# Gated long-convolution and local-attention block with MLP over two sequences

A Trainium2 kernel in Tile, and a series of changes to it. Each change is traced through the code, then its result is given.

The kernel runs one block over two sequences of 1024 and 512 positions, with features on partitions. `stream` walks a list of units: it loads weights two units ahead, splits them into high and low float32r parts one unit ahead, and `mm3` sums three products into a PSUM tile. Side generators for the filter, attention, convolution and norms are interleaved by `pump`, which keeps a modelled clock, and counters such as `S.wait` hold a generator back until its inputs have been issued. Most work tiles share the tag `g` with 36 slots, and Tile derives the semaphores from the tile accesses. The Activation engine follows code order throughout, and PE and DVE do so during the opening norm and modulation.

## The inputs

The reference program's inputs, by name, type and shape:

~~~text
x_prompt: float32 [1, 1024, 1024]
x_sample: float32 [1, 512, 1024]
c_prompt: float32 [1, 1024]
c_sample: float32 [1, 1024]
rel_bias: float32 [32, 12]
ada_w: float32 [1, 1024, 6144]
ada_b: float32 [1, 6144]
norm1_g: float32 [1, 1024]
w_in: float32 [1, 1024, 6656]
conv_w: float32 [1, 3, 2304]
conv_b: float32 [1, 2304]
filt_w1: float32 [1, 33, 64]
filt_b1: float32 [1, 64]
filt_w2: float32 [1, 64, 64]
filt_b2: float32 [1, 64]
filt_w3: float32 [1, 64, 64]
filt_b3: float32 [1, 64]
filt_freq: float32 [1, 64]
filt_w_out: float32 [1, 64, 1536]
hyena_d: float32 [1, 768]
q_norm_g: float32 [1, 12, 64]
k_norm_g: float32 [1, 12, 64]
w_hy_br: float32 [1, 768, 1024]
w_at_br: float32 [1, 256, 1024]
w_out: float32 [1, 1024, 1024]
norm2_g: float32 [1, 1024]
w_up: float32 [1, 1024, 4096]
w_down: float32 [1, 4096, 1024]
~~~

## The kernel

This version passes the check below. Parts that the changes do not touch are left out, as marked.

~~~python
import math
from contextlib import ExitStack
import numpy as np
import concourse.bacc as bacc
import concourse.bass as bass
import concourse.tile as tile
from concourse import mybir
from concourse.bass_utils import run_bass_kernel_spmd
F32 = mybir.dt.float32
F32R = mybir.dt.float32r
AF = mybir.ActivationFunctionType
ALU = mybir.AluOpType
AX = mybir.AxisListType
D = 1024
LA, LB = 1024, 512
DH = 768
NB, HEADS = 32, 12
EPS = 1e-6
MASK = -1e30
P16 = 16
LN_EXP, TRIG, SIGMOID = "natural_log_exp_and_others", "trig_and_small", "sigmoid_and_others"
MAGIC = 12582912.0
TWO_PI = 2.0 * math.pi
PI_C1 = 6.28125
PI_C2 = float(np.float32(TWO_PI - PI_C1))
PI_LIM = 3.1415925
BIAS = ((1, 191, 1, 384), (4, 255, 1, 512), (16, 127, 2, 256), (16, 127, 4, 256))
# ... lines 28 to 47 left out
def _filter_consts(L):
    Q = 2 * L // 32
    J = Q // 4
# ... lines 51 to 84 left out
def _stage2(L):
    N = 2 * L
    Q = N // 32
# ... lines 88 to 163 left out
def _cols(v, n):
    return np.asarray(v).reshape(n, 128).T
def _layout(i):
# ... lines 167 to 172 left out
    a["ada"] = i["ada_w"][0][:, 2048:].T.reshape(32, 128, D)
    def tiles(w, kt):
        n = w.shape[1] // 128
        return w.reshape(kt, 128, n, 128).transpose(2, 1, 0, 3).reshape(n, 128, kt * 128)
    a["ada1"] = i["ada_w"][0][:, :2048].reshape(4, 2, 128, 2, 4, 256).transpose(4, 0, 2, 1, 3, 5).reshape(4, 4, 128, 1024)
    w = i["w_in"][0]
    z = tiles(w[:, :2304], 8)
    order = [m for c in range(6) for m in (6 + c, 12 + c, c)]
    a["w_z"] = z[order]
    qk = tiles(w[:, 2304:2304 + 1536], 8)
    a["w_qk"] = qk[[m for g in range(3) for m in (2 * g, 2 * g + 1, 6 + 2 * g, 7 + 2 * g)]]
    v = w[:, 3840:4608].reshape(2, 4, 128, 3, 256)
    a["w_v"] = v.transpose(3, 0, 2, 1, 4).reshape(6, 128, 1024)
    g = tiles(w[:, 4608:], 8)
    a["w_g"] = g[[m for c in range(8) for m in (c, 8 + c)]]
    a["w_hy"] = tiles(i["w_hy_br"][0], 6)
    t = tiles(i["w_at_br"][0].reshape(2, 2, 64, D).transpose(1, 0, 2, 3).reshape(256, D), 2)
    a["w_at"] = t.reshape(2, 4, 128, 256).transpose(0, 2, 1, 3).reshape(2, 128, 1024)
    a["w_o"] = tiles(i["w_out"][0], 8)
    a["w_up"] = tiles(i["w_up"][0], 8)
    wd = i["w_down"][0].reshape(8, 4, 128, 4, 2, 128)
    a["w_dn"] = wd.transpose(0, 3, 2, 4, 1, 5).reshape(32, 128, 1024)
    cw = i["conv_w"][0].reshape(3, 18, 128)[:, order]
    cb = i["conv_b"][0].reshape(18, 128)[order]
    def dup(x):
        return np.concatenate([x, x])[:, None]
# ... lines 199 to 225 left out
    def __init__(self, gen):
        self.gen, self.ready, self.done = gen, 0.0, False
class Unit:
    def __init__(self, chunks, body, ratio=0.5, before=None, after=None):
        self.chunks, self.body, self.ratio, self.before, self.after = chunks, body, ratio, before, after
        self.pool = False
MM = 0.216
RZA = 1.0
RQA = 0.7
RGA = 0.6
RQB = 0.4
RZB = 0.4
RGB = 0.4
RMA = 0.5
RMB = 0.2
LMLP = 4.0
LTAP = 1.2
LRS = 2.0
LSM = 2.5
LEX = 2.0
LPT = 2.0
LADA = 4.0
LRB = 2.5
WT = 2
# ... lines 250 to 252 left out
WMID = 1
WA = 2
CAP = 8.0
CPM = 1000
LLD = 8.0
LY = 6.0
LSI = 0.5
ADAU = 0
G8 = 8
YAU = 12
O6 = 4
GP = 36
POOL = ("qkvB",)
ORD = ((0, 0), (1, 0), (1, 1), (0, 1), (1, 2), (0, 2))
def _program(ctx, tc, d, outs):
    nc = tc.nc
    cp = ctx.enter_context(tc.tile_pool(name="cp", bufs=1))
    wp = ctx.enter_context(tc.tile_pool(name="wp", bufs=2))
    gp = ctx.enter_context(tc.tile_pool(name="gp", bufs=GP))
    sp = ctx.enter_context(tc.tile_pool(name="sp", bufs=4))
    pp_mm = ctx.enter_context(tc.tile_pool(name="pmm", bufs=2, space=bass.MemoryType.PSUM))
    pp_s = ctx.enter_context(tc.tile_pool(name="ps", bufs=4, space=bass.MemoryType.PSUM))
    dp = ctx.enter_context(tc.tile_pool(name="dp", bufs=1, space=bass.MemoryType.DRAM))
    V, A, T, G_ = nc.vector, nc.scalar, nc.tensor, nc.gpsimd
# ... lines 277 to 279 left out
    def tagged(name, gen):
        while True:
            old, phase[0] = phase[0], name
            try:
                c = next(gen)
            except StopIteration:
                return
            finally:
                phase[0] = old
            yield c
    def nm(s):
        cnt[0] += 1
        return f"{phase[0]}__{s}{cnt[0]}"
    def g(shape=(1024,), dt=F32):
        return gp.tile([128, *shape], dt, tag="g", name=nm("g"))
    def psm():
        return pp_mm.tile([128, 1024], F32, tag="mm", name=nm("mm"))
    def pss():
        return pp_s.tile([128, 512], F32, tag="s", name=nm("s"))
    def pss2():
        return pss().rearrange("p (a b) -> p a b", a=2)
    def dram(shape):
        return dp.tile(list(shape), F32, name=nm("dr"))
    rr = [0]
    def copy(out, in_):
        rr[0] += 1
        if rr[0] % CPM:
            A.copy(out, in_)
        else:
            V.tensor_copy(out, in_)
    held = [None]
    def table(name):
        if held[0] != name:
            A.preload_act_table_set(name)
            held[0] = name
    def split(raw, hi, lo, eng=None):
        A.copy(hi, raw)
        (eng or V).tensor_tensor(lo, raw, hi.bitcast(F32), ALU.subtract)
    clock, bal = [0.0], [0.0]
    sides = []
    def start(name, gen, first=False):
        s = Side(tagged(name, gen))
        sides.insert(0 if first else len(sides), s)
        return s
    def advance(s):
        r = next(s.gen, None)
        if r is None:
            sides.remove(s)
            s.done = True
            return 0.0
        c, lat = r
        clock[0] += c
        s.ready = clock[0] + lat
        return c
    def ready():
        return next((s for s in sides if s.ready <= clock[0]), None)
    def pump(c, ratio):
        clock[0] += c
        bal[0] = min(bal[0] + c * ratio, CAP)
        while bal[0] > 0:
            s = ready()
            if s is None:
                return
            bal[0] -= advance(s)
    def finish(*which):
        for w in which:
            while not w.done:
# ... lines 347 to 349 left out
                else:
                    advance(s)
    def par(gens, width):
        pend, act = list(gens), []
        end = 0.0
        while pend or act:
            while pend and len(act) < width:
                act.append([pend.pop(0), 0.0])
            k = next((a for a in act if a[1] <= clock[0]), None)
            if k is None:
                yield 0.0, min(a[1] for a in act) - clock[0]
                continue
            r = next(k[0], None)
            if r is None:
                act.remove(k)
                continue
            k[1] = clock[0] + r[0] + r[1]
            end = max(end, k[1])
            yield r[0], 0.0
        yield 0.0, max(end - clock[0], 0.0)
    def wdma(u):
        u.raw = []
        for i, (src, n) in enumerate(u.chunks):
            raw = g() if i else wp.tile([128, 1024], F32, tag="wraw", name=nm("wr"))
            dma(raw[:, :n], src)
            u.raw.append(raw)
    def wsplit(u):
        u.w = []
        for i, (src, n) in enumerate(u.chunks):
            if i:
                hi, lo = g(dt=F32R), g(dt=F32R)
            else:
                hi = wp.tile([128, 1024], F32R, tag="whi", name=nm("wh"))
                lo = wp.tile([128, 1024], F32R, tag="wlo", name=nm("wl"))
            split(u.raw[i][:, :n], hi[:, :n], lo[:, :n], G_ if u.pool else None)
            u.w.append((hi, lo))
        del u.raw
    def stream(units, first=0):
        n = len(units)
        for i, (name, u) in enumerate(units):
            if i < first:
                continue
            phase[0] = name
            if u.before:
                u.before()
            if i + 2 < n:
                wdma(units[i + 2][1])
            if i + 1 < n:
                wsplit(units[i + 1][1])
            for c in u.body(u.w):
                pump(c, u.ratio)
            u.w = None
            if u.after:
                u.after()
    csq = cp.tile([128, 514], F32, name="csq")
# ... lines 405 to 408 left out
    spread = cp.tile([128, 4, 128], F32R, name="spread")
    f1uh, f1ul = (cp.tile([128, 128], F32R, name=n) for n in ("f1uh", "f1ul"))
    prm = cp.tile([128, 152], F32, name="prm")
# ... lines 412 to 416 left out
    gq8 = cp.tile([128, 6], F32, name="gq8")
    V.tensor_scalar(gq8, gq, 0.125, None, ALU.mult)
    fwt = cp.tile([128, 384], F32, name="fwt")
    def csq_load():
        dma(csq, d["c_sq"])
    def spread_load():
        t = g((640,))
        dma(t, d["c_spread"])
        V.tensor_copy(spread, t[:, 0:512].rearrange("p (a b) -> p a b", a=4))
        return t[:, 512:640]
    def consts_load(f1u):
        dma(fwt, d["fw"][:, 0:384])
        split(f1u, f1uh, f1ul)
    SA, SB = Seq(), Seq()
    for S, n, L, idx in ((SA, "a", LA, 0), (SB, "b", LB, 1)):
# ... lines 432 to 435 left out
        S.nt = S.Q // 4
        S.tiles = L // 128
        S.od = (1, 4, L // 128)
        S.x = d["x" + n]
        S.out = outs[idx]
        S.feats, S.decay = d["c_feats_" + n], d["c_decay_" + n]
        S.fw, S.bw = d["c_fw_" + n], d["c_bw_" + n]
        S.q, S.k, S.v, S.rq, S.O, S.st, S.wait = {}, {}, {}, {}, {}, {}, {}
    class Feat:
        def __init__(self, S, dt=F32):
            self.S, self.dt, self.t = S, dt, {}
        def __call__(self, k):
            per = 1024 // self.S.L
            if k // per not in self.t:
                self.t[k // per] = g((per, self.S.L), self.dt)
            return self.t[k // per][:, k % per, :]
    ada = cp.tile([128, 2, 48], F32, name="adam")
    modA = cp.tile([128, 2, 2, 8], F32, name="modA")
    def mod(S, sec, m):
        c = sec * 8 + m
        return ada[:, S.idx, c:c + 1]
    cct = cp.tile([128, 256], F32, name="cct")
    def silu_cols():
        sg = g((256,))
        dma(cct, d["cct"])
        table(SIGMOID)
        A.activation(sg, cct, AF.Sigmoid)
        table(LN_EXP)
        V.tensor_tensor(cct, cct, sg, ALU.mult)
    def ada_load(qt):
        wts = []
        for k2 in range(4):
            wt = g((2, 512))
            w = dma(wt, d["ada1"][qt, k2].rearrange("p (a b) -> p a b", a=2))
            wts.append(wt)
        return wts, w.ins
    def ada_first(wts):
        ps = pss()
        for k in range(8):
            cg = 32 * (k % 4)
            T.matmul(ps[cg:cg + 32], cct[:, 32 * k:32 * k + 32], wts[k // 2][:, k % 2], start=k < 4, stop=k >= 4)
        return ps
    def ada_cols(qt, ps):
        av = ada.rearrange("p i (s h m) -> p i h s m", h=4, m=2)
        bv = adab.rearrange("p (s h m) -> p h s m", h=4, m=2)
        rows = g((512,))
        A.copy(rows, ps)
        po = pss()
        for m in range(4):
            mm = T.matmul(po[:, 2 * m:2 * m + 2], rows[:, 128 * m:128 * m + 128], sel, start=True, stop=True)
        pv = po[:, :8].rearrange("p (s m i) -> p i s m", s=2, i=2)
        for i in range(2):
            V.tensor_tensor(av[:, i, qt, 0:2], pv[:, i], bv[:, qt, 0:2], ALU.add)
        ada_scale(0, 2 * qt, 2)
        return mm.ins
    def ada_rest():
        csl = [g((1024,)) for _ in range(2)]
        for i in range(2):
            sg = g((1024,))
            dma(csl[i], d["cc"][i:i + 1].broadcast_to([128, 1024]))
            table(SIGMOID)
            A.activation(sg, csl[i], AF.Sigmoid)
            V.tensor_tensor(csl[i], csl[i], sg, ALU.mult)
        wt = []
        def load(c):
            t = g((1024,))
            dma(t, d["ada"][c - 16])
            wt.append(t)
        load(16)
        yield 0.0, 5.0
# ... lines 506 to 518 left out
            V.scalar_tensor_tensor(modA[:, n, i, k0:k0 + nk], ada[:, i, sc:sc + nk], 1.0, gg[:, k0:k0 + nk],
                                   ALU.add, ALU.mult)
    def rsqrt(a, y, t):
        table(LN_EXP)
        A.activation(y, a, AF.Ln)
        A.activation(y, y, AF.Exp, scale=-0.5)
        V.tensor_tensor(t, a, y, ALU.mult)
        V.scalar_tensor_tensor(t, t, -0.5, y, ALU.mult, ALU.mult)
        V.scalar_tensor_tensor(y, t, 1.5, y, ALU.add, ALU.mult)
    def row_rsqrt(src, col, ng):
        pq = pss()
        for c in range(ng):
            T.matmul(pq[32 * c:32 * c + 32, :256], col, src[:, 256 * c:256 * c + 256], start=True, stop=True)
        return (yield from row_root(pq, ng))
    def row_root(pq, ng):
        n = 32 * ng
# ... lines 535 to 559 left out
    def norm_first(S, x):
# ... lines 561 to 578 left out
        yield y
    def norm_scale(S, x, y, n, ks):
        us = [g((S.L,)) for _ in ks]
        for k, u in zip(ks, us):
            V.scalar_tensor_tensor(u, x(k), modA[:, n, S.idx, k:k + 1], y, ALU.mult, ALU.mult)
        return us
    def norm_shift(S, us, n, hi, lo, ks):
        for k, u in zip(ks, us):
            A.activation(hi(k), u, AF.Identity, bias=mod(S, 3 * n, k))
        for k, u in zip(ks, us):
            V.scalar_tensor_tensor(lo(k), u, mod(S, 3 * n, k), hi(k).bitcast(F32), ALU.add, ALU.subtract)
    def norm_tiles(S, x, y, n, hi, lo, ks):
        norm_shift(S, norm_scale(S, x, y, n, ks), n, hi, lo, ks)
    def norm(S, x, n, hi, lo, summed=False):
        L = S.L
# ... lines 594 to 604 left out
        for k in range(0, 8, 2):
# ... lines 606 to 609 left out
            yield 0.0, 2.0
    def mm3(S, ps, w, xh, xl, kt, woff=0):
        wh, wl = w
        for k in range(kt):
            sl = slice(woff + 128 * k, woff + 128 * k + 128)
            for p, (ww, xx) in enumerate(((wh, xh), (wh, xl), (wl, xh))):
                for c in range(S.nch):
                    T.matmul(ps[:, 512 * c:512 * c + 512], ww[:, sl], xx(k)[:, 512 * c:512 * c + 512],
                             start=k == 0 and p == 0, stop=k == kt - 1 and p == 2)
            if k % 2 or S.nch == 2:
                yield 3 * MM * (2 if S.nch == 2 else 2)
    def filt_gen(S):
        L, J, Q, nt = S.L, S.J, S.Q, S.nt
        ncol = 32 * J
        S.spec = [dram((128, nt, 256)) for _ in range(3)]
        ft = g((ncol,))
        dma(ft[:66], S.feats)
        fwo = g((DH,))
        dma(fwo, d["fw"][:, 384:])
        sall = g((J // 2, 128)), g((J // 2, 128))
        for s in sall:
            G_.memset(s, 0.0)
        yield 0.0, 3.0
        h = ft[:66]
        for layer in range(3):
            kk = 66 if layer == 0 else 128
            ps = pss()
            arg, t = g((ncol,)), g((ncol,))
            T.matmul(ps[:, :ncol], fwt[:kk, 128 * layer:128 * layer + 128], h, start=True, stop=True)
            V.tensor_scalar(arg, ps[:, :ncol], fb[:, layer:layer + 1], fr, ALU.add, ALU.mult)
            V.tensor_scalar(t, arg, 1.0 / TWO_PI, MAGIC, ALU.mult, ALU.add)
            V.tensor_scalar(t, t, MAGIC, None, ALU.subtract)
            V.scalar_tensor_tensor(arg, t, -PI_C1, arg, ALU.mult, ALU.add)
            V.scalar_tensor_tensor(arg, t, -PI_C2, arg, ALU.mult, ALU.add)
            V.tensor_scalar(arg, arg, PI_LIM, -PI_LIM, ALU.min, ALU.max)
            yield 0.9, LMLP
            if layer < 2:
                h = g((ncol,))
                table(TRIG)
                A.activation(h, arg, AF.Sin)
                yield 0.0, 0.6
        del h, t
        nq, nj = Q // 2, J // 2
        table(TRIG)
        for ck in range(2):
            A.activation(sall[ck][0:64, :, 0:64], arg[64 * ck:64 * ck + 64].rearrange("p (j c) -> p j c", c=64), AF.Sin)
        yield 0.0, 1.0
        for j in range(J):
            dst = sall[j // nj][64:128, j % nj, 64:128]
            q0 = Q - 4 * j - 3
            pc = [(0, q0, 0, 48), (48, 0, 1, 15) if j == 0 else (48, q0 + 3, 0, 16)]
            if j and q0 // nq == (q0 + 3) // nq:
                pc = [(0, q0, 0, 64)]
            table(TRIG)
            for o, q, p, n in pc:
                ck, c = q // nq, 16 * (q % nq) + p
                A.activation(dst[:, o:o + n], arg[64 * ck:64 * ck + 64, c:c + n], AF.Sin)
            if j % 4 == 3:
                yield 0.0, 1.0
        del arg
        yield from par([filt_third(S, th, sall, fwo) for th in range(3)], 1)
    def filt_third(S, th, sall, fwo):
        J, nt = S.J, S.nt
        cs = slice(256 * th, 256 * th + 256)
        acc = g((2, 256))
        G_.memset(acc, 0.0)
        hd = sp.tile([1, 256], F32, tag="hd", name=nm("hd"), bufs=1)
        dma(hd, d["hd"][:, cs])
        k2 = {}
        s1 = dram((J, 128, 256))
        def taps(jg):
            dec = g((4, 256))
            dma(dec, S.decay[th, jg])
            yield 0.0, 3.0
            kt = g((4, 256))
# ... lines 685 to 696 left out
        def stage1(jg):
# ... lines 698 to 704 left out
            del k2[jg]
            dma(s1[4 * jg:4 * jg + 4].rearrange("j p c -> p j c"), st)
        yield from par([taps(jg) for jg in range(J // 4)], WT)
        yield from stage1(J // 4 - 1)
        pn = pss()
        for i in range(2):
            T.matmul(pn[:, :256], ones, acc[:, i], start=i == 0, stop=i == 1)
        rn = sp.tile([128, 256], F32, tag="rn", name=nm("rn"), bufs=2)
        V.reciprocal(rn, pn[:, :256])
        tmp = g((256,))
        V.tensor_tensor(tmp[0:1], pn[0:1, :256], hd, ALU.mult)
        V.tensor_tensor(k2[0][0:1, 0], k2[0][0:1, 0], tmp[0:1], ALU.add)
        del pn, acc
        yield 0.9, 0.0 if J > 8 else 3.0
        yield from par([stage1(jg) for jg in list(range(1, J // 4 - 1)) + [0]], WS1)
        yield 0.0, 3.0
        def stage2(eg):
# ... lines 722 to 735 left out
    def cmat(src, eg):
        cm = wp.tile([128, 4, 128], F32, tag="cm", name=nm("cm"), bufs=4)
        dma(cm, src[eg])
        return cm
    def stage2_load(S, s1, eg):
# ... lines 741 to 748 left out
        return t
    def conv_gen(S, th):
        J, Q, nt, L = S.J, S.Q, S.nt, S.L
        s1 = dram((J, 128, 256))
# ... lines 753 to 842 left out
    def zhy_unit(S, ct, m, ratio):
        L = S.L
        i = 3 * ct + m
        def body(ws):
            if i == 0:
                S.x0 = [dram((128, L)) for _ in range(6)]
                S.yhy = [dram((128, L)) for _ in range(6)]
                S.uv = {}
            ps = psm()
            yield from mm3(S, ps, ws[0], S.uh, S.ul, 8)
            t = g((L,))
            A.activation(t, ps[:, :L], AF.Identity, bias=cb[:, i:i + 1], scale=cw[:, 18 + i:19 + i])
            V.scalar_tensor_tensor(t[:, 1:L], ps[:, 0:L - 1], cw[:, i:i + 1], t[:, 1:L], ALU.mult, ALU.add)
            V.scalar_tensor_tensor(t[:, 0:L - 1], ps[:, 1:L], cw[:, 36 + i:37 + i], t[:, 0:L - 1], ALU.mult, ALU.add)
            if m == 0:
                S.x1 = t
            elif m == 1:
                uv = g((L,))
                V.tensor_tensor(uv.rearrange("c (h p q) -> c p h q", p=16, q=4),
                                t.rearrange("c (p h q) -> c p h q", p=16, q=4),
                                S.x1.rearrange("c (p h q) -> c p h q", p=16, q=4), ALU.mult)
                S.uv.setdefault(ct // 2, []).append(uv)
                S.x1 = None
            else:
                dma(S.x0[ct], t)
        return Unit([(d["w_z"][i], 1024)], body, ratio)
    def q_unit(S, gi, f, ratio):
        L, dil, nt = S.L, S.od[gi], S.tiles
        def body(ws):
            if f == 0:
                S.q[gi] = Feat(S)
                S.rq[gi] = sp.tile([128, 4, 8], F32, tag=f"rq{S.n}{gi}", name=nm("rq"), bufs=1)
                S.wait[gi] = 0
            ps = psm()
            yield from mm3(S, ps, ws[0], S.uh, S.ul, 8)
            pv = ps[:, :L].rearrange("p (s r) -> p r s", r=dil)
            sq = g((L,))
            A.activation(sq.rearrange("p (r s) -> p r s", r=dil), pv, AF.Square)
            A.activation(S.q[gi](f).rearrange("p (r s) -> p r s", r=dil), pv, AF.Copy,
                         scale=gq8[:, 2 * gi + f:2 * gi + f + 1])
            S.wait[gi] += 1
            def post():
                yield 0.0, 2.5
                nq = L // 4
                pq = pss()
                for c in range(4):
                    T.matmul(pq[32 * c:32 * c + 32, :nq], indh, sq[:, nq * c:nq * c + nq], start=True, stop=True)
                sm = g((nq,))
                copy(sm[:, :nq], pq[:, :nq])
                yield 0.0017 * nq, 0.5
                pq = pss()
                for h in range(nq // 128):
                    T.transpose(pq[:, 128 * h:128 * h + 128], sm[:, 128 * h:128 * h + 128], ident)
                n2 = 2 * nt
                a = sp.tile([128, 16], F32, tag="sma", name=nm("sma"), bufs=2)
                y = sp.tile([128, 16], F32, tag="smy", name=nm("smy"), bufs=2)
                t = sp.tile([128, 16], F32, tag="smt", name=nm("smt"), bufs=2)
                V.tensor_scalar(a[:, :n2].rearrange("p (c h f) -> p c h f", c=4, f=2),
                                pq[:, :nq].rearrange("p (h c f) -> p c h f", c=4, f=32)[:, :, :, 0:2],
                                EPS, None, ALU.add)
                yield 0.0009 * nq, LRS
                rsqrt(a[:, :n2], y[:, :n2], t[:, :n2])
                V.tensor_copy(S.rq[gi][:, f:4:2, :nt].rearrange("p h i -> p i h"),
                              y[:, :n2].rearrange("p (i h) -> p i h", h=2))
                S.wait[gi] -= 1
                yield 0.0, 0.0
            start("qkv" + S.N, post(), True)
        return Unit([(d["w_qk"][4 * gi + f], 1024)], body, ratio)
    def k_unit(S, gi, f, ratio):
        L, dil = S.L, S.od[gi]
        def body(ws):
            if f == 0:
                S.k[gi] = Feat(S)
            ps = psm()
            yield from mm3(S, ps, ws[0], S.uh, S.ul, 8)
            raw, sq = g((L,)), g((L,))
            A.activation(sq, ps[:, :L], AF.Square)
            A.activation(raw, ps[:, :L], AF.Copy, scale=gk[:, 2 * gi + f:2 * gi + f + 1])
            S.wait[gi] += 1
            def post():
                yield 0.0, 2.5
                ng = 2 * S.nch
                wr = yield from row_rsqrt(sq, indh, ng)
                for c in range(S.nch):
                    cs = slice(512 * c, 512 * c + 512)
                    ps = row_spread(wr, c, ng)
                    V.tensor_tensor(S.k[gi](f).rearrange("p (r s) -> p s r", r=dil)[:, cs.start // dil:cs.stop // dil],
                                    raw[:, cs].rearrange("p (s r) -> p s r", r=dil),
                                    ps.rearrange("p (s r) -> p s r", r=dil), ALU.mult)
                yield 0.43 * S.nch, 0.0
                yield 0.0, 2.0
                S.wait[gi] -= 1
            start("qkv" + S.N, post(), True)
        return Unit([(d["w_qk"][4 * gi + 2 + f], 1024)], body, ratio)
    def v_unit(S, gi, ratio):
        L, dil, nt = S.L, S.od[gi], S.tiles
        if gi == 0:
            vt = [(0, 64)] + [(64 + 128 * i, 128) for i in range(nt - 1)] + [(L - 64, 64)]
        else:
            vt = [(128 * i, 128) for i in range(nt)]
        def body(ws):
            S.v[gi] = []
            per = L // dil
            for i0 in range(0, len(vt), 4):
                grp = vt[i0:i0 + 4]
                ps = psm().rearrange("p (a b) -> p a b", a=4)
                vo = g((4, 256))
                for a_, (t0, n) in enumerate(grp):
                    for k in range(8):
                        wh, wl = ws[k // 4]
                        ks = slice(256 * (k % 4), 256 * (k % 4) + 256)
                        for p, (ux, wx) in enumerate(((S.uh, wh), (S.uh, wl), (S.ul, wh))):
                            uv = ux(k).rearrange("p (s r) -> p r s", r=dil)
                            lh = uv[:, t0 // per, t0 % per:t0 % per + n]
                            T.matmul(ps[:n, a_], lh, wx[:, ks], start=k == 0 and p == 0, stop=k == 7 and p == 2)
                        if k % 4 == 3:
                            yield 6 * MM
                full = [a_ for a_, (t0, n) in enumerate(grp) if n == 128]
                if full:
                    copy(vo[:, full[0]:full[-1] + 1], ps[:, full[0]:full[-1] + 1])
                for a_, (t0, n) in enumerate(grp):
                    if n < 128:
                        copy(vo[:n, a_], ps[:n, a_])
                    S.v[gi].append((t0, n, vo[:, a_]))
        return Unit([(d["w_v"][2 * gi], 1024), (d["w_v"][2 * gi + 1], 1024)], body, ratio)
    def att_gen(S, gi):
        L, dil, nt = S.L, S.od[gi], S.tiles
        per = L // dil
        while S.wait[gi]:
            yield 0.0, 1.0
        O = Feat(S)
        st = sp.tile([128, 8, 8], F32, tag=f"st{S.n}{gi}", name=nm("st"), bufs=1)
        x0, bias = bias_load(S, gi)
        q, kx, rq, vts = S.q.pop(gi), S.k.pop(gi), S.rq.pop(gi), S.v.pop(gi)
        yield 0.0, 4.0
        def chain(i, hh):
            n0 = 128 * i
            if gi == 0:
                k0, k1 = max(0, n0 - 64), min(L, n0 + 192)
            else:
                k0 = n0 // per * per
                k1 = min(k0 + per, n0 + 192)
            nk = k1 - k0
            pieces = [(t0 - k0, min(n, k1 - t0), vv) for t0, n, vv in vts if k0 <= t0 < k1]
            np_ = len(pieces)
            ps = pss2()
            s = sp.tile([128, 2, 256], F32, tag="sc", name=nm("sc"), bufs=4)
            for f in range(2):
                T.matmul(ps[:, f, :nk], q(f)[64 * hh:64 * hh + 64, n0:n0 + 128],
                         kx(f)[64 * hh:64 * hh + 64, k0:k1], start=True, stop=True)
            for f in range(2):
                h = 2 * f + hh
                o = (k0 - n0 + 64, k0 - n0 + 128, 0)[gi] - x0
                V.scalar_tensor_tensor(s[:, f, :nk], ps[:, f, :nk], rq[:, 2 * hh + f, i:i + 1],
                                       bias[h][:, o:o + nk], ALU.mult, ALU.add)
            V.tensor_reduce(st[:, i, 2 * hh:2 * hh + 2], s[:, :, :nk], AX.X, ALU.max, negate=True)
            yield 0.0034 * nk, LSM
            table(LN_EXP)
            for f in range(2):
                sl = 2 * hh + f
                A.activation(s[:, f, :nk], s[:, f, :nk], AF.Exp, bias=st[:, i, sl:sl + 1],
                             accum_out=st[:, i, 4 + sl:5 + sl])
            yield 0.0, LEX
            pt = pss().rearrange("p (a b) -> p a b", a=4)
            pT = sp.tile([128, 4, 128], F32, tag="pT", name=nm("pT"), bufs=3)
            for f in range(2):
                for j, (o, n, _) in enumerate(pieces):
                    T.transpose(pt[:n, f * np_ + j], s[:, f, o:o + n], ident)
            if all(n == 128 for _, n, _ in pieces):
                copy(pT[:, :2 * np_], pt[:, :2 * np_])
            else:
                for j, (o, n, _) in enumerate(pieces):
                    copy(pT[:n, j:2 * np_:np_], pt[:n, j:2 * np_:np_])
            yield 0.22 * np_, LPT
            po = pss()
            for j, (o, n, vv) in enumerate(pieces):
                for f in range(2):
                    h = 2 * f + hh
                    T.matmul(po[64 * f:64 * f + 64, :128], vv[:n, 64 * h:64 * h + 64], pT[:n, f * np_ + j],
                             start=j == 0, stop=j == np_ - 1)
            t0 = n0 % per * dil + n0 // per
            copy(O(hh)[:, t0:t0 + 127 * dil + 1:dil], po[:, :128])
            yield 0.25 * np_, 0.0
        yield from par([chain(i, hh) for i in range(nt) for hh in range(2)], WA)
        S.O[gi], S.st[gi] = O, st
    def natural(S, gi, dt):
        dil, nt = S.od[gi], S.tiles
        m = S.L // dil // 128
        w = dt.rearrange("(h s r) c -> h s r c", h=m, r=dil)
        return [(slice(h, nt, m), w[h]) for h in range(m)]
    def combine_gen(S):
# ... lines 1034 to 1041 left out
        for gi in (1, 2):
            t = sp.tile([128, 8, 8], F32, tag=f"nat{gi}", name=nm("nat"), bufs=1)
# ... lines 1044 to 1046 left out
        m = sp.tile([128, 8, 4], F32, tag="cm_m", name=nm("cmm"), bufs=1)
        V.tensor_tensor(m[:, :nt], st[0][:, :nt, 0:4], st[1][:, :nt, 0:4], ALU.min)
        V.tensor_tensor(m[:, :nt], m[:, :nt], st[2][:, :nt, 0:4], ALU.min)
        den = sp.tile([128, 8, 4], F32, tag="cm_d", name=nm("cmd"), bufs=1)
        t = sp.tile([128, 8, 4], F32, tag="cm_t", name=nm("cmt"), bufs=1)
        w = sp.tile([128, 8, 12], F32, tag="cm_w", name=nm("cmw"), bufs=1)
        al = sp.tile([128, 8, 24], F32R, tag="cm_a", name=nm("cma"), bufs=1)
        for gi in range(3):
            wg = w[:, :nt, 4 * gi:4 * gi + 4]
            V.tensor_tensor(wg, m[:, :nt], st[gi][:, :nt, 0:4], ALU.subtract)
            table(LN_EXP)
            A.activation(wg, wg, AF.Exp)
            V.tensor_tensor(t[:, :nt] if gi else den[:, :nt], wg, st[gi][:, :nt, 4:8], ALU.mult)
            if gi:
                V.tensor_tensor(den[:, :nt], den[:, :nt], t[:, :nt], ALU.add)
# ... lines 1062 to 1094 left out
    def bias_setup():
        rb = sp.tile([33, 12], F32, tag="rb", name="rb", bufs=1)
        dma(rb[0:32], d["rb"])
        V.memset(rb[32:33], 1.0)
        off = 0
        for bi, (_, _, _, W) in enumerate(BIAS):
            gi = min(bi, 2)
            oh = g((W,))
            dma(oh[:33], d["c_onehot"][:, off:off + W])
            yield 0.0, 3.0
            ps = pss()
            T.matmul(ps[0:4, :W], rb[:, 4 * gi:4 * gi + 4], oh[:33], start=True, stop=True)
            ev = g((512,))
            copy(ev[0:4, :W], ps[0:4, :W])
            dt = dram((4, 128, W))
            dma(dt, ev[0:4, :W].unsqueeze(1).broadcast_to([4, 128, W]))
            bias_d.append(dt.rearrange("h p w -> h (p w)"))
            off += W
            yield 0.9, 0.0
    def bias_load(S, gi):
        bi = gi if gi < 2 else 2 + S.idx
        W = BIAS[bi][3]
        x0, nk = (128, 128) if gi == 1 and S.L == 512 else (0, W - 128)
        per = 1024 // max(nk, 256)
        out = []
        for h in range(4):
            if h % per == 0:
                t = g((per, nk))
            sk = bias_d[bi][h, 127:127 + 128 * (W - 1)].rearrange("(p w) -> p w", w=W - 1)
            dma(t[:, h % per], sk[:, x0:x0 + nk])
            out.append(t[:, h % per])
        return x0, out
    def gate_unit(S, m, ratio):
        def body(ws):
            if m == 0:
                S.gt = [dram((128, S.L)) for _ in range(16)]
            ps = psm()
            yield from mm3(S, ps, ws[0], S.uh, S.ul, 8)
            t = g((S.L,))
            copy(t, ps[:, :S.L])
            dma(S.gt[m], t)
            if m == 15:
                S.uh = S.ul = None
# ... lines 1138 to 1145 left out
    def load_gate(S, m):
        gs = []
        for b in range(2):
            t = g((S.L,))
            dma(t, S.gt[2 * m + b])
            gs.append(t)
        return gs
    def mix_unit(S, m, ratio, before=None):
        L = S.L
        def body(ws):
            if m == 0:
                S.mx = Feat(S)
                S.gl = {0: load_gate(S, 0)}
            if m < 7:
                S.gl[m + 1] = load_gate(S, m + 1)
            gs = S.gl.pop(m)
            table(SIGMOID)
            for t in gs:
                A.activation(t, t, AF.Sigmoid)
            if m % 4 == 0:
                S.wat = ws[1]
            ps = psm()
            yield from mm3(S, ps, ws[0], S.yh, S.yl, 6)
            V.tensor_tensor(gs[0], ps[:, :L], gs[0], ALU.mult)
            ps = psm()
            yield from mm3(S, ps, S.wat, S.yath, S.yatl, 2, woff=256 * (m % 4))
            V.tensor_tensor(gs[1], ps[:, :L], gs[1], ALU.mult)
            G_.tensor_tensor(S.mx(m), gs[0], gs[1], ALU.add)
            if m == 7:
                S.yh = S.yl = S.yath = S.yatl = S.wat = None
                S.mh, S.ml = Feat(S, F32R), Feat(S, F32R)
                for k in range(8):
                    split(S.mx(k), S.mh(k), S.ml(k))
                S.mx = None
# ... lines 1180 to 1183 left out
    def out_unit(S, m, ratio, keep):
        L = S.L
        def body(ws):
            if m == 0:
                S.h = Feat(S) if keep else None
                S.hd = None if keep else [dram((128, L)) for _ in range(8)]
            x = g((L,))
            dma(x, S.x[m])
            ps = psm()
            yield from mm3(S, ps, ws[0], S.mh, S.ml, 8)
            h = S.h(m) if keep else g((L,))
            V.scalar_tensor_tensor(h, ps[:, :L], mod(S, 2, m), x, ALU.mult, ALU.add)
            square_sum(S, h, m)
            if not keep:
                dma(S.hd[m], h)
            if m == 7:
                S.mh = S.ml = None
        return Unit([(d["w_o"][m], 1024)], body, ratio)
    def up_unit(S, n, ratio=0.5, after=None):
        L = S.L
        def body(ws):
            if n == 0:
                S.hid = {}
            ps = psm()
            yield from mm3(S, ps, ws[0], S.uh, S.ul, 8)
            r = g((L,))
            A.activation(r, ps[:, :L], AF.Relu)
            V.scalar_tensor_tensor(r, ps[:, :L], 0.0, r, ALU.max, ALU.mult)
            hh, hl = g((L,), F32R), g((L,), F32R)
            split(r, hh, hl)
            S.hid[n] = (hh, hl)
            if n == 31:
                S.uh = S.ul = None
        return Unit([(d["w_up"][n], 1024)], body, ratio, None, after)
    def down_unit(S, gr, mp, ratio=0.5):
        L = S.L
        def body(ws):
            hs = [S.hid[4 * gr + k] for k in range(4)]
            for m2 in range(2):
                m = 2 * mp + m2
                ps = psm()
                yield from mm3(S, ps, ws[0], lambda k: hs[k][0], lambda k: hs[k][1], 4, woff=512 * m2)
                V.scalar_tensor_tensor(S.h(m), ps[:, :L], mod(S, 5, m), S.h(m), ALU.mult, ALU.add)
                if gr == 7:
                    dma(S.out[m], S.h(m))
            if mp == 3:
                for k in range(4):
                    del S.hid[4 * gr + k]
        return Unit([(d["w_dn"][4 * gr + mp], 1024)], body, ratio)
    def ff_units(S, ratio=0.5, after=None):
        us = [up_unit(S, n, ratio) for n in range(4)]
        for gr in range(8):
# ... lines 1236 to 1241 left out
    def feats(S):
        S.uh, S.ul = Feat(S, F32R), Feat(S, F32R)
# ... lines 1244 to 1250 left out
    def seq(*gens):
        for gen in gens:
            yield from gen
    units = []
    def add(name, us):
        units.extend((name, u) for u in us)
        for u in us:
            u.pool = name in POOL
        return us
    H = {}
    def qkv_a(gi):
        us = add("qkvA", [q_unit(SA, gi, 0, RQA), q_unit(SA, gi, 1, RQA), k_unit(SA, gi, 0, RQA),
                          k_unit(SA, gi, 1, RQA), v_unit(SA, gi, RQA)])
        def b0():
            H["bias"] = start("bias", bias_setup())
        def att():
            finish(H["bias"])
            H["attA", gi] = start("attA", att_gen(SA, gi))
        if gi == 0:
            us[0].before = b0
        us[-1].after = att
    def zhy_a(th):
        us = add("zhyA", [zhy_unit(SA, ct, m, RZA) for ct in (2 * th, 2 * th + 1) for m in range(3)])
        def conv():
# ... lines 1275 to 1281 left out
    def g0():
        H["ada"] = start("ada", ada_rest())
    us[ADAU].before = g0
    def g8():
        finish(H["attA", 1])
        H["normB"] = start("normB", prep(SB), True)
    us[G8].before = g8
    def q0():
        finish(H["attA", 2], H["normB"])
        H["combA"] = start("combineA", combine_gen(SA))
        H["filtB"] = start("filtB", filt_gen(SB))
    for gi in range(3):
        us = add("qkvB", [q_unit(SB, gi, 0, RQB), q_unit(SB, gi, 1, RQB), k_unit(SB, gi, 0, RQB),
                          k_unit(SB, gi, 1, RQB), v_unit(SB, gi, RQB)])
        if gi == 0:
            us[0].before = q0
        def att(gi=gi):
            H["attB", gi] = start("attB", att_gen(SB, gi))
        us[-1].after = att
    for th in range(3):
        us = add("zhyB", [zhy_unit(SB, ct, m, RZB) for ct in (2 * th, 2 * th + 1) for m in range(3)])
        def conv(th=th):
            finish(H["filtB"])
            H["convB", th] = start("convB", conv_gen(SB, th))
        us[-1].after = conv
    us = add("gateB", [gate_unit(SB, m, RGB) for m in range(16)])
    def yA():
        finish(H["combA"])
        H["yA"] = start("mixA", load_y(SA), True)
# ... lines 1311 to 1344 left out
    csq_load()
    xA = Feat(SA)
    for k in range(8):
        dma(xA(k), SA.x[k])
    feats(SA)
    u0, u1 = units[0][1], units[1][1]
    loads = [ada_load(0)]
    f1u = spread_load()
    wdma(u0)
    loads.append(ada_load(1))
    wdma(u1)
    loads += [ada_load(2), ada_load(3)]
    last = loads[3][1]
    with tc.manual_schedule(engines={mybir.EngineType.PE, mybir.EngineType.DVE}):
        n1 = norm_first(SA, xA)
        next(n1)
        ps = ada_first(loads[0][0])
        y = next(n1)
        ada_cols(0, ps)
        wsplit(u0)
        bodies = [tagged(units[0][0], u0.body(u0.w))]
        def products(i):
            for _ in range(2):
                next(bodies[i], None)
        for qt in range(4):
            norm_tiles(SA, xA, y, 0, SA.uh, SA.ul, (2 * qt, 2 * qt + 1))
            if qt < 3:
                ps = ada_first(loads[qt + 1][0])
                lmm = ada_cols(qt + 1, ps)
            if qt == 0:
                wsplit(u1)
                bodies.append(tagged(units[1][0], u1.body(u1.w)))
            if qt < 3:
                products(0)
                products(1)
    with tc.issue_after(last), tc.issue_after(lmm):
        u0.before()
        consts_load(f1u)
        wdma(units[2][1])
        H["filtA"] = start("filtA", filt_gen(SA))
        advance(H["filtA"])
        for body in bodies:
            for c in body:
                pump(c, 0.0 if body is bodies[0] else RQA)
            if body is bodies[0]:
                wsplit(units[2][1])
                wdma(units[3][1])
        stream(units, 2)
def build(arrays):
    nc = bacc.Bacc("TRN2", target_bir_lowering=False, num_devices=1)
    d = {n: nc.dram_tensor(n, a.shape, mybir.dt.from_np(a.dtype), kind="ExternalInput").ap()
         for n, a in arrays.items()}
    outs = [nc.dram_tensor(n, s, F32, kind="ExternalOutput").ap()
            for n, s in (("out_a", (8, 128, LA)), ("out_b", (8, 128, LB)))]
    with tile.TileContext(nc) as tc:
        with ExitStack() as ctx:
            ctx.enter_context(tc.manual_schedule(engines={mybir.EngineType.Activation}))
            _program(ctx, tc, d, outs)
    return nc
# ... lines 1404 to 1412 left out
~~~

## The check

Each version is built for the chip and then run in the instruction-level simulator with its race detector on. The run must end, and the outputs must be finite and agree with the reference within bounds. A version can fail by a data race (a PSUM bank conflict among them), a semaphore race, a deadlock, NaN or inf, wrong values, a read of memory that it has not written, or a refusal by the build. The simulator fills memory that was never written with NaN and refuses most reads of bytes that still belong to an earlier tile. Tile gives a tile its slot at its first write; tiles of one tag take their slots in the order in which the code first writes them, while other ready work may be reordered; a deadlock over slots is found when the kernel is built.

## Change 1, to the kernel above

This one passes the check and is taken as given; some later changes start from it.

~~~diff
--- before.py
+++ after.py
@@ -440,7 +440,7 @@
         S.out = outs[idx]
         S.feats, S.decay = d["c_feats_" + n], d["c_decay_" + n]
         S.fw, S.bw = d["c_fw_" + n], d["c_bw_" + n]
-        S.q, S.k, S.v, S.rq, S.O, S.st, S.wait = {}, {}, {}, {}, {}, {}, {}
+        S.q, S.k, S.v, S.vT, S.rq, S.O, S.st, S.wait = {}, {}, {}, {}, {}, {}, {}, {}
     class Feat:
         def __init__(self, S, dt=F32):
             self.S, self.dt, self.t = S, dt, {}
~~~

## Change 2, on top of change 1

~~~diff
--- before.py
+++ after.py
@@ -181,8 +181,7 @@
     a["w_z"] = z[order]
     qk = tiles(w[:, 2304:2304 + 1536], 8)
     a["w_qk"] = qk[[m for g in range(3) for m in (2 * g, 2 * g + 1, 6 + 2 * g, 7 + 2 * g)]]
-    v = w[:, 3840:4608].reshape(2, 4, 128, 3, 256)
-    a["w_v"] = v.transpose(3, 0, 2, 1, 4).reshape(6, 128, 1024)
+    a["w_v"] = tiles(w[:, 3840:4608], 8)
     g = tiles(w[:, 4608:], 8)
     a["w_g"] = g[[m for c in range(8) for m in (c, 8 + c)]]
     a["w_hy"] = tiles(i["w_hy_br"][0], 6)
@@ -934,7 +933,7 @@
                 S.wait[gi] -= 1
             start("qkv" + S.N, post(), True)
         return Unit([(d["w_qk"][4 * gi + 2 + f], 1024)], body, ratio)
-    def v_unit(S, gi, ratio):
+    def v_unit(S, gi, f, ratio):
         L, dil, nt = S.L, S.od[gi], S.tiles
         if gi == 0:
             vt = [(0, 64)] + [(64 + 128 * i, 128) for i in range(nt - 1)] + [(L - 64, 64)]
@@ -1106,9 +1105,11 @@
             T.matmul(ps[0:4, :W], rb[:, 4 * gi:4 * gi + 4], oh[:33], start=True, stop=True)
             ev = g((512,))
             copy(ev[0:4, :W], ps[0:4, :W])
-            dt = dram((4, 128, W))
-            dma(dt, ev[0:4, :W].unsqueeze(1).broadcast_to([4, 128, W]))
-            bias_d.append(dt.rearrange("h p w -> h (p w)"))
+            dv = dram((4, W))
+            dma(dv, ev[0:4, :W])
+            dt = dram((129, 4, W))
+            dma(dt[0:128], dv.unsqueeze(0).broadcast_to([128, 4, W]))
+            bias_d.append(dt.rearrange("p h w -> (p h w)"))
             off += W
             yield 0.9, 0.0
     def bias_load(S, gi):
@@ -1120,7 +1121,8 @@
         for h in range(4):
             if h % per == 0:
                 t = g((per, nk))
-            sk = bias_d[bi][h, 127:127 + 128 * (W - 1)].rearrange("(p w) -> p w", w=W - 1)
+            o, row = h * W + 127, 4 * W - 1
+            sk = bias_d[bi][o:o + 128 * row].rearrange("(p w) -> p w", w=row)
             dma(t[:, h % per], sk[:, x0:x0 + nk])
             out.append(t[:, h % per])
         return x0, out
@@ -1260,7 +1262,7 @@
     H = {}
     def qkv_a(gi):
         us = add("qkvA", [q_unit(SA, gi, 0, RQA), q_unit(SA, gi, 1, RQA), k_unit(SA, gi, 0, RQA),
-                          k_unit(SA, gi, 1, RQA), v_unit(SA, gi, RQA)])
+                          k_unit(SA, gi, 1, RQA), v_unit(SA, gi, 0, RQA), v_unit(SA, gi, 1, RQA)])
         def b0():
             H["bias"] = start("bias", bias_setup())
         def att():
@@ -1292,7 +1294,7 @@
         H["filtB"] = start("filtB", filt_gen(SB))
     for gi in range(3):
         us = add("qkvB", [q_unit(SB, gi, 0, RQB), q_unit(SB, gi, 1, RQB), k_unit(SB, gi, 0, RQB),
-                          k_unit(SB, gi, 1, RQB), v_unit(SB, gi, RQB)])
+                          k_unit(SB, gi, 1, RQB), v_unit(SB, gi, 0, RQB), v_unit(SB, gi, 1, RQB)])
         if gi == 0:
             us[0].before = q0
         def att(gi=gi):
~~~

The change packs `w_v` with `tiles`, gives `v_unit` a parameter `f` and calls it twice per group, and stores the bias rows in DRAM position-major with a new skewed read. Two things are to be checked: whether the skewed rows read in `bias_load` stay within written parts of `dt`, and whether the slices `v_unit`'s body takes from `ws` match the layout of `w_v`.

`bias_setup` writes `dt[0:128]`, 128 rows of four heads of `W` values; row 128 is never written. In `bias_load`, element (p, x) of `sk` lies at `h * W + 127` plus p·(4W − 1) + x, which equals p·4W + h·W + (127 − p + x). The DMA takes only `x0:x0 + nk`, and x never exceeds W − 129, so 127 − p + x runs from 0 to W − 2. Every read stays inside head h of rows 0 to 127, which are written.

`tiles(w[:, 3840:4608], 8)` puts weight row 128·k + p, output 128·m + c at column 128·k + c of `w_v[m]`. The body still takes `ks = slice(256 * (k % 4), 256 * (k % 4) + 256)` from `ws[k // 4]`, meant as 256 outputs of k-tile k. For k = 1 it gets k-tiles 2 and 3 of one 128-output block and multiplies them by feature tile 1.

Of the 16 blocks read, only the first half of k = 0 and the second half of k = 7 fit. The body never reads `f`, so the second call repeats the same sums. Values are wrong for both sequences.

Verdict: it gives wrong values.

Result: the version gave wrong values.

~~~text
output 0 (1, 1024, 1024): relative error 1.710e-01 (under 2e-2 is asked for); farthest at (0, 184, 648): -894.6873779296875 for -2355.796875
output 1 (1, 512, 1024): relative error 1.551e-01 (under 2e-2 is asked for); farthest at (0, 0, 171): 377.3862609863281 for 1613.7666015625
~~~

## Change 3, on top of change 1

~~~diff
--- before.py
+++ after.py
@@ -934,37 +934,45 @@
                 S.wait[gi] -= 1
             start("qkv" + S.N, post(), True)
         return Unit([(d["w_qk"][4 * gi + 2 + f], 1024)], body, ratio)
-    def v_unit(S, gi, ratio):
+    def v_unit(S, gi, f, ratio):
         L, dil, nt = S.L, S.od[gi], S.tiles
         if gi == 0:
             vt = [(0, 64)] + [(64 + 128 * i, 128) for i in range(nt - 1)] + [(L - 64, 64)]
         else:
             vt = [(128 * i, 128) for i in range(nt)]
+        def post():
+            yield 0.0, 2.5
+            vT = S.vT.pop(gi)
+            for i0 in range(0, len(vt), 4):
+                vo = g((4, 256))
+                for i1 in range(i0, min(i0 + 4, len(vt)), 2):
+                    pair = vt[i1:i1 + 2]
+                    ps = pss2()
+                    for a_, (t0, n) in enumerate(pair):
+                        for h in range(2):
+                            T.transpose(ps[:n, a_, 128 * h:128 * h + 128], vT(h)[:, t0:t0 + n], ident)
+                    o = i1 - i0
+                    if all(n == 128 for _, n in pair):
+                        copy(vo[:, o:o + len(pair)], ps[:, :len(pair)])
+                    else:
+                        for a_, (t0, n) in enumerate(pair):
+                            copy(vo[:n, o + a_], ps[:n, a_])
+                    for a_, (t0, n) in enumerate(pair):
+                        S.v[gi].append((t0, n, vo[:, o + a_]))
+                    yield 0.5, 0.0
+            S.wait[gi] -= 1
+            yield 0.0, 0.0
         def body(ws):
-            S.v[gi] = []
-            per = L // dil
-            for i0 in range(0, len(vt), 4):
-                grp = vt[i0:i0 + 4]
-                ps = psm().rearrange("p (a b) -> p a b", a=4)
-                vo = g((4, 256))
-                for a_, (t0, n) in enumerate(grp):
-                    for k in range(8):
-                        wh, wl = ws[k // 4]
-                        ks = slice(256 * (k % 4), 256 * (k % 4) + 256)
-                        for p, (ux, wx) in enumerate(((S.uh, wh), (S.uh, wl), (S.ul, wh))):
-                            uv = ux(k).rearrange("p (s r) -> p r s", r=dil)
-                            lh = uv[:, t0 // per, t0 % per:t0 % per + n]
-                            T.matmul(ps[:n, a_], lh, wx[:, ks], start=k == 0 and p == 0, stop=k == 7 and p == 2)
-                        if k % 4 == 3:
-                            yield 6 * MM
-                full = [a_ for a_, (t0, n) in enumerate(grp) if n == 128]
-                if full:
-                    copy(vo[:, full[0]:full[-1] + 1], ps[:, full[0]:full[-1] + 1])
-                for a_, (t0, n) in enumerate(grp):
-                    if n < 128:
-                        copy(vo[:n, a_], ps[:n, a_])
-                    S.v[gi].append((t0, n, vo[:, a_]))
-        return Unit([(d["w_v"][2 * gi], 1024), (d["w_v"][2 * gi + 1], 1024)], body, ratio)
+            if f == 0:
+                S.v[gi] = []
+                S.vT[gi] = Feat(S)
+            ps = psm()
+            yield from mm3(S, ps, ws[0], S.uh, S.ul, 8)
+            copy(S.vT[gi](f).rearrange("p (r s) -> p r s", r=dil), ps[:, :L].rearrange("p (s r) -> p r s", r=dil))
+            if f == 1:
+                S.wait[gi] += 1
+                start("qkv" + S.N, post(), True)
+        return Unit([(d["w_v"][2 * gi + f], 1024)], body, ratio)
     def att_gen(S, gi):
         L, dil, nt = S.L, S.od[gi], S.tiles
         per = L // dil
@@ -1106,9 +1114,11 @@
             T.matmul(ps[0:4, :W], rb[:, 4 * gi:4 * gi + 4], oh[:33], start=True, stop=True)
             ev = g((512,))
             copy(ev[0:4, :W], ps[0:4, :W])
-            dt = dram((4, 128, W))
-            dma(dt, ev[0:4, :W].unsqueeze(1).broadcast_to([4, 128, W]))
-            bias_d.append(dt.rearrange("h p w -> h (p w)"))
+            dv = dram((4, W))
+            dma(dv, ev[0:4, :W])
+            dt = dram((129, 4, W))
+            dma(dt[0:128], dv.unsqueeze(0).broadcast_to([128, 4, W]))
+            bias_d.append(dt.rearrange("p h w -> (p h w)"))
             off += W
             yield 0.9, 0.0
     def bias_load(S, gi):
@@ -1120,7 +1130,8 @@
         for h in range(4):
             if h % per == 0:
                 t = g((per, nk))
-            sk = bias_d[bi][h, 127:127 + 128 * (W - 1)].rearrange("(p w) -> p w", w=W - 1)
+            o, row = h * W + 127, 4 * W - 1
+            sk = bias_d[bi][o:o + 128 * row].rearrange("(p w) -> p w", w=row)
             dma(t[:, h % per], sk[:, x0:x0 + nk])
             out.append(t[:, h % per])
         return x0, out
@@ -1260,7 +1271,7 @@
     H = {}
     def qkv_a(gi):
         us = add("qkvA", [q_unit(SA, gi, 0, RQA), q_unit(SA, gi, 1, RQA), k_unit(SA, gi, 0, RQA),
-                          k_unit(SA, gi, 1, RQA), v_unit(SA, gi, RQA)])
+                          k_unit(SA, gi, 1, RQA), v_unit(SA, gi, 0, RQA), v_unit(SA, gi, 1, RQA)])
         def b0():
             H["bias"] = start("bias", bias_setup())
         def att():
@@ -1292,7 +1303,7 @@
         H["filtB"] = start("filtB", filt_gen(SB))
     for gi in range(3):
         us = add("qkvB", [q_unit(SB, gi, 0, RQB), q_unit(SB, gi, 1, RQB), k_unit(SB, gi, 0, RQB),
-                          k_unit(SB, gi, 1, RQB), v_unit(SB, gi, RQB)])
+                          k_unit(SB, gi, 1, RQB), v_unit(SB, gi, 0, RQB), v_unit(SB, gi, 1, RQB)])
         if gi == 0:
             us[0].before = q0
         def att(gi=gi):
~~~

The change computes values feature-major with `mm3` into `S.vT`, transposes them in a side generator `post`, and re-lays the bias table in DRAM. Two things are to be checked: whether each 128-column block of `w_v` that `mm3` reads holds the k-tile and output columns it assumes, and whether `att_gen` pops `S.v[gi]` only after `post` has appended every piece.

`mm3` takes `sl = slice(woff + 128 * k, woff + 128 * k + 128)` and multiplies it by `xh(k)`. For `w_v[2 * gi + f]` this assumes that block k is k-tile k of outputs 128·f to 128·f + 127 of the group. The array is still packed by `v.transpose(3, 0, 2, 1, 4).reshape(6, 128, 1024)`, where column 256·kk + c is k-tile 4·f + kk, output c of 256. Block k therefore holds k-tile 4·f + k // 2 and output half k % 2.

For f = 0, block 1 is k-tile 0 with outputs 128 to 255, multiplied by feature tile 1; this value of f uses no weight row from 512 up. Only block 0 of f = 0 and block 7 of f = 1 fit, 2 of 16, so `S.vT` holds wrong sums.

The body of f = 1 runs `S.wait[gi] += 1` before it ends, and `stream` calls `u.after()` only then. `att_gen` loops on `while S.wait[gi]:`, and `post` decrements after its last append. The ordering holds, but attention in both sequences weights wrong values.

Verdict: it gives wrong values.

Result: the version gave wrong values.

~~~text
output 0 (1, 1024, 1024): relative error 1.706e-01 (under 2e-2 is asked for); farthest at (0, 1014, 950): -2621.06005859375 for -1154.5948486328125
output 1 (1, 512, 1024): relative error 1.554e-01 (under 2e-2 is asked for); farthest at (0, 7, 381): 3956.300537109375 for 2881.051513671875
~~~

## Change 4, to the kernel above

~~~diff
--- before.py
+++ after.py
@@ -645,12 +645,10 @@
             yield 0.9, LMLP
             if layer < 2:
                 h = g((ncol,))
-                table(TRIG)
                 A.activation(h, arg, AF.Sin)
                 yield 0.0, 0.6
         del h, t
         nq, nj = Q // 2, J // 2
-        table(TRIG)
         for ck in range(2):
             A.activation(sall[ck][0:64, :, 0:64], arg[64 * ck:64 * ck + 64].rearrange("p (j c) -> p j c", c=64), AF.Sin)
         yield 0.0, 1.0
@@ -660,7 +658,6 @@
             pc = [(0, q0, 0, 48), (48, 0, 1, 15) if j == 0 else (48, q0 + 3, 0, 16)]
             if j and q0 // nq == (q0 + 3) // nq:
                 pc = [(0, q0, 0, 64)]
-            table(TRIG)
             for o, q, p, n in pc:
                 ck, c = q // nq, 16 * (q % nq) + p
                 A.activation(dst[:, o:o + n], arg[64 * ck:64 * ck + 64, c:c + n], AF.Sin)
~~~

The change removes the three `table(TRIG)` calls in `filt_gen`, leaving the other preloads and the `held` record in place. Two things are to be checked: whether each `AF.Sin` activation runs with a table set containing Sin active, and whether later Exp, Ln and Sigmoid activations find their set active when `table` skips a preload because `held[0]` already names it.

Every `AF.Sin` in `filt_gen` runs on `A`: one for each of layers 0 and 1, two filling partitions 0 to 63 of the `sall` tiles, and the pieces of the `j` loop. `A.preload_act_table_set(name)` names no tile, so removing its calls takes away no writer and no reader, and the remaining Activation instructions keep their order. The Trainium skill (ScalarE: Activation LUTs) states that a pass of the compiler back end puts a load before every activation that needs one. Each Sin therefore has its set active without the explicit preload.

`held` is a Python list that the printed code reads only inside `table`. Suppose it names `LN_EXP` when the Sin activations are issued: it still names `LN_EXP` afterwards, so `table(LN_EXP)` in `rsqrt` emits nothing although Sin's set is the active one. The next `A.activation(y, a, AF.Ln)` then needs another set.

The loads are placed by the activations in the instruction stream and not by `held[0]`, so one is placed there, and likewise before a later Exp or Sigmoid. A stale record affects the table loads; operands and outputs are unchanged.

Verdict: it passes the check.

Result: the version passed the check.

## Change 5, to the kernel above

~~~diff
--- before.py
+++ after.py
@@ -479,7 +479,7 @@
         av = ada.rearrange("p i (s h m) -> p i h s m", h=4, m=2)
         bv = adab.rearrange("p (s h m) -> p h s m", h=4, m=2)
         rows = g((512,))
-        A.copy(rows, ps)
+        (A.copy if qt else V.tensor_copy)(rows, ps)
         po = pss()
         for m in range(4):
             mm = T.matmul(po[:, 2 * m:2 * m + 2], rows[:, 128 * m:128 * m + 128], sel, start=True, stop=True)
@@ -493,7 +493,6 @@
         for i in range(2):
             sg = g((1024,))
             dma(csl[i], d["cc"][i:i + 1].broadcast_to([128, 1024]))
-            table(SIGMOID)
             A.activation(sg, csl[i], AF.Sigmoid)
             V.tensor_tensor(csl[i], csl[i], sg, ALU.mult)
         wt = []
~~~

The change moves the `rows` copy in `ada_cols` to the Vector engine for `qt` 0 and removes the `table(SIGMOID)` call in `ada_rest`. Two things are to be checked: whether the manual PE and DVE orders let that copy follow `ada_first` and precede the `sel` matmuls without a circular wait, and whether activations after `ada_rest` run with their table set active given what `held[0]` records.

`ada_first` issues eight matmuls with `cg = 32 * (k % 4)`, two for each 32-partition quadrant, so all 128 partitions and 512 columns of `ps` are written. The code order is `ps = ada_first(loads[0][0])`, `y = next(n1)`, `ada_cols(0, ps)`. On PE the eight matmuls precede the four `sel` matmuls; on DVE the copy follows whatever the `y` step adds. The copy reads only `ps`, produced earlier, and the `sel` matmuls read only `rows` and `sel`, so neither order waits on a later instruction. `rows` keeps its place among the first writes of tag `g`. The Trainium skill (PSUM — Partial Sum Buffer) lets VectorE read PSUM, and both tiles are F32, so the copied values are the same.

In `ada_rest`, `A.activation(sg, csl[i], AF.Sigmoid)` now runs while `held[0]` names whatever set was last requested. A later `table` call with that name emits no preload although Sigmoid has run in between. The Trainium skill (ScalarE: Activation LUTs) says that the compiler back end puts a load before every activation that needs one, so both the Sigmoid and the activation after it find their set active.

Verdict: it passes the check.

Result: the version passed the check.
